# A change to a kernel

A Trainium2 kernel in raw Bass. Each change is traced through the code before it is run; then its result is given, and at the end why.

## The inputs

From the reference program:

~~~python
D_MODEL = 1024
BATCH = 1
SEQ = 512
DEPTH = 2
N_EVEN = (DEPTH + 1) // 2
N_ODD = DEPTH // 2
A_HEADS = 8
A_HEAD_DIM = 64
IDX_HEADS = 4
IDX_DIM = 64
TOPK_MAX = 256
Q_BLOCK = 128
B_HEADS = 4
B_DK = 64
B_DV = 128
GLA_RANK = 16
GLA_TAU = 16.0
GLA_CHUNK = 64
C_WIDTH = D_MODEL
CONV_WIDTH = 31
REL_BUCKETS = 32
REL_MAX_EXACT = 16
REL_MAX_DIST = 128
EPS = 1e-6
A_W = A_HEADS * A_HEAD_DIM
B_KW = B_HEADS * B_DK
B_VW = B_HEADS * B_DV
EVEN_SPLIT = [A_W, A_W, A_W, A_W,
              IDX_HEADS * IDX_DIM, IDX_DIM, IDX_HEADS,
              B_KW, B_KW, B_VW, B_VW, GLA_RANK]
EVEN_COLS = int(sum(EVEN_SPLIT))
ODD_SPLIT = [C_WIDTH, C_WIDTH, C_WIDTH]
ODD_COLS = int(sum(ODD_SPLIT))
MIX_W = A_W + B_VW
kernel_name = "hybrid_dsa_gla_conformer_block"
_drawn_inputs = setup_inputs
def setup_inputs(seed: int = 0) -> dict:
    key = jax.random.key(seed)
    ks = jax.random.split(key, 20)
    f32 = jnp.float32
    nrm = lambda k, shape, s: jax.random.normal(k, shape, f32) * s
    return {
        "x": nrm(ks[0], (BATCH, SEQ, D_MODEL), 1.0),
        "rel_bias": nrm(ks[1], (REL_BUCKETS, A_HEADS), 0.5),
        "norm_even": 1.0 + nrm(ks[2], (N_EVEN, D_MODEL), 0.02),
        "w_in_even": nrm(ks[3], (N_EVEN, D_MODEL, EVEN_COLS), D_MODEL ** -0.5),
        "w_gla_lr": nrm(ks[4], (N_EVEN, GLA_RANK, B_KW), GLA_RANK ** -0.5),
        "b_gla_lr": nrm(ks[5], (N_EVEN, B_KW), 0.1),
        "gla_norm": 1.0 + nrm(ks[6], (N_EVEN, B_DV), 0.02),
        "w_out_even": nrm(ks[7], (N_EVEN, MIX_W, D_MODEL), MIX_W ** -0.5),
        "norm_odd": 1.0 + nrm(ks[8], (N_ODD, D_MODEL), 0.02),
        "w_in_odd": nrm(ks[9], (N_ODD, D_MODEL, ODD_COLS), D_MODEL ** -0.5),
        "conv_w": nrm(ks[10], (N_ODD, CONV_WIDTH, C_WIDTH), CONV_WIDTH ** -0.5),
        "conv_b": nrm(ks[11], (N_ODD, C_WIDTH), 0.02),
        "conv_ln_g": 1.0 + nrm(ks[12], (N_ODD, C_WIDTH), 0.02),
        "conv_ln_b": nrm(ks[13], (N_ODD, C_WIDTH), 0.02),
        "w_out_odd": nrm(ks[14], (N_ODD, C_WIDTH, D_MODEL), C_WIDTH ** -0.5),
        "norm_f": 1.0 + nrm(ks[15], (D_MODEL,), 0.02),
    }
def setup_inputs(seed=0):
    import zlib
    import numpy as np
    out = dict(_drawn_inputs(seed))
    spreads = {}
    factors = {'norm_even': 2.949,
     'b_gla_lr': 2.97,
     'gla_norm': 6.568,
     'norm_odd': 6.336,
     'conv_b': 4.409,
     'conv_ln_g': 7.643,
     'conv_ln_b': 8.0,
     'norm_f': 2.864}
    for name, (base, spread) in spreads.items():
        noise = np.random.default_rng([zlib.crc32(name.encode()), seed]).standard_normal(out[name].shape)
        drawn = base * np.exp(spread * noise) if base else spread * noise
        out[name] = __import__('jax').numpy.asarray(drawn.astype(out[name].dtype))
    for name, factor in factors.items():
        out[name] = (out[name] * factor).astype(out[name].dtype)
    return out
~~~

## The kernel

This version passes the check below. Parts that the changes do not touch are left out, as marked.

~~~python
from contextlib import ExitStack
import concourse.bass as bass
from concourse import mybir
F32 = mybir.dt.float32
F32R = mybir.dt.float32r
BF16 = mybir.dt.bfloat16
I32 = mybir.dt.int32
U8 = mybir.dt.uint8
ALU = mybir.AluOpType
ACT = mybir.ActivationFunctionType
AX = mybir.AxisListType
P = 128
D = 1024
S = 512
KC = D // P
TB = S // P
EPS = 1e-6
AH, AD = 8, 64
IH, ID = 4, 64
BH, DK, DV = 4, 64, 128
RANK = 16
TAU = 16.0
# ... lines 23 to 29 stand in the diff
C_QA, C_KA, C_VA, C_GA = 0, 512, 1024, 1536
C_QI = 2048
C_KI = C_QI + IH * ID
C_WI = C_KI + ID
C_QB = C_WI + IH
# ... lines 35 to 38 left out
M_KI = ID + RANK + IH
B_FIRST = (4, 5, 6, 7, 0, 1, 2, 3)
def bucket_starts():
    import math
    first = {}
    for d in range(S):
# ... lines 45 to 50 left out
def plan_slots():
# ... lines 52 to 54 left out
    s = [a("e", C_QI),
         ("a", (0,), [(0, "e", C_KI, ID), (ID, "e", C_LR, RANK), (ID + RANK, "e", C_WI, IH)]),
         a("e", C_QB), a("e", C_KB)]
    s += b("e", C_VB, up)
    s += [a("e", C_QA), a("e", C_QA + 256), a("e", C_KA), a("e", C_KA + 256)]
    s += b("e", C_VA, up) + b("e", C_GB, up) + b("e", C_GA, up)
# ... lines 61 to 67 stand in the diff
                 norm_odd, w_in_odd, conv_w, conv_b, conv_ln_g, conv_ln_b, w_out_odd, norm_f, out):
    SLOTS = plan_slots()
    NS = len(SLOTS)
    WSRC = {"e": w_in_even[0], "oe": w_out_even[0], "o": w_in_odd[0], "oo": w_out_odd[0]}
    S_VB, S_QA, S_KA, S_VA, S_GB, S_GA, S_OE, S_ODD, S_OO = 4, 6, 8, 10, 12, 14, 16, 20, 32
    FIRST, evac_by = {}, []
    CHUNK, GATE = {}, {}
    for j, (kind, ks, pieces) in enumerate(SLOTS):
        if kind == "a":
            FIRST[j] = len(evac_by)
            if S_ODD <= j < S_OO:
                c0 = pieces[0][2]
                if c0 < D:
                    CHUNK[j] = c0 // P
# ... lines 82 to 87 left out
        elif j % 2 == 0:
            FIRST[j] = FIRST[j + 1] = len(evac_by)
            evac_by += ["residual" if j >= S_OE else "act"] * TB
    def evacs_through(g, who):
        return sum(1 for e in evac_by[:g + 1] if e == who)
# ... lines 93 to 97 left out
    with ctx:
        def sb(name, shape, dt=F32):
            return ctx.enter_context(nc.sbuf_tensor(name, shape, dt))
        def sem(name):
            return ctx.enter_context(nc.semaphore(name))
# ... lines 103 to 105 left out
        hT_hi = sb("hT_hi", [P, KC, S], F32R)
        hT_lo = sb("hT_lo", [P, KC, S], F32R)
# ... lines 108 to 110 left out
        r_qa = sb("r_qa", [P, 2048])
        r_ka = sb("r_ka", [P, 2048])
        r_va = sb("r_va", [P, 2048])
        r_vb = sb("r_vb", [P, 2048])
        r_qkb = sb("r_qkb", [P, 2048])
# ... lines 116 to 120 left out
        ones = sb("ones", [P, P])
        level_mask = sb("level_mask", [P, 6, P], U8)
        NROW = CW + 5
        pvec = sb("pvec", [P, KC, NROW])
# ... lines 125 to 127 left out
        w_lr = sb("w_lr", [ID + RANK, BH * DK])
        lwT = sb("lwT", [M_KI, S])
# ... lines 130 to 146 left out
        qaT = r_qa[:].rearrange("p (c t) -> p c t", c=4)
        kaT = r_ka[:].rearrange("p (c t) -> p c t", c=4)
        va = r_va[:].rearrange("p (t d) -> p t d", t=TB)
        vb = r_vb[:].rearrange("p (t d) -> p t d", t=TB)
        qbT = r_qkb[:, 0:1024]
        kbT = r_qkb[:, 1024:2048]
        gate_a = r_qkb[:].rearrange("p (t d) -> p t d", t=TB)
        gate_b = vb
        qiT = r_qa[:, 0:1024].rearrange("p (c t) -> p c t", c=2)
        kiT = r_qa[:, 1024:1536]
        relu_b = [r_ka[:, 512 * i:512 * i + 512] for i in range(4)]
        score = {tb: r_va[:, o:o + P * (tb + 1)] for tb, o in ((1, 0), (2, 256), (3, 640))}
# ... lines 159 to 166 left out
        iota_i = r_vb[:, 0:128].bitcast(I32)
        iota_p = r_vb[:, 128:256].bitcast(I32)
        ixor = r_vb[:, 256:384].bitcast(I32)
        ixor_up = r_vb[:, 384:512].bitcast(I32)
        ishift = r_vb[:, 512:640].bitcast(I32)
        bias_rev = r_vb[0:AH, 1024:1664]
# ... lines 173 to 175 left out
        sq_b = [r_g[:, 3072 + 512 * i:3584 + 512 * i] for i in (0, 1)]
        conv_y = lambda c: (r_oa if c < 4 else r_ob)[:, 512 * (c % 4):512 * (c % 4) + 512]
        PADW = S + CW - 1
        upad = [r_va[:, 576 * i:576 * i + PADW] for i in range(3)]
        sgl = [r_vb[:, 512 * i:512 * i + 512] for i in (0, 1)]
# ... lines 181 to 190 stand in the diff
        ROW_NE, ROW_NO, ROW_CB, ROW_LG, ROW_LB = CW, CW + 1, CW + 2, CW + 3, CW + 4
        def hx(tb, c):
            return (oa if c < 4 else ob)[:, tb, P * (c % 4):P * (c % 4) + P]
        bank = [ctx.enter_context(nc.psum_tensor(f"bank{i}", [P, 512], F32)) for i in range(8)]
        x_in = [sem(f"x_in{t}") for t in range(TB)]
# ... lines 196 to 207 left out
        half_squares = sem("half_squares")
# ... lines 209 to 219 left out
        group_done = sem("group_done")
        act_emptied = sem("act_emptied")
        dve_emptied = sem("dve_emptied")
        ki_ready = sem("ki_ready")
        ki_twice = sem("ki_twice")
# ... lines 225 to 254 left out
        pv_done = sem("pv_done")
        oa_emptied = sem("oa_emptied")
        gates_silu = sem("gates_silu")
        u_ready = sem("u_ready")
        conv_done = sem("conv_done")
# ... lines 260 to 266 stand in the diff
        lndiag_ready = sem("lndiag_ready")
        lnrstd_wide = sem("lnrstd_wide")
        topk_step = sem("topk_step")
# ... lines 270 to 275 stand in the diff
        mixed_b = sem("mixed_b")
        mixed_a = sem("mixed_a")
        scaled = sem("scaled")
        ln_silu = sem("ln_silu")
        m_ready = sem("m_ready")
# ... lines 281 to 290 left out
        for s_, its in ITEM_STEP.items():
# ... lines 292 to 298 left out
        def wait_slot_used(eng, j):
            if SLOTS[j][0] == "a":
                eng.wait_ge(group_done, FIRST[j] + (1 if j == 1 else 2))
            elif j % 2:
                eng.wait_ge(group_done, FIRST[j] + TB)
            else:
# ... lines 305 to 310 stand in the diff
            x_rows = x[0].rearrange("(t p) d -> t p d", p=P)
            sp.dma_start(x_t[:, 0, :], x_rows[0]).then_inc(x_in[0], 16)
            sp.dma_start(param_rows[0:CW, :], conv_w[0]).then_inc(params_in, 16)
            for r, v in ((ROW_NE, norm_even), (ROW_NO, norm_odd), (ROW_CB, conv_b), (ROW_LG, conv_ln_g),
                         (ROW_LB, conv_ln_b)):
                sp.dma_start(param_rows[r:r + 1, :], v).then_inc(params_in, 16)
            sp.dma_start(small_rows[0:2, :], b_gla_lr[0].rearrange("(a n) -> a n", a=2)).then_inc(params_in, 16)
            sp.dma_start(small_rows[2:3, :], gla_norm).then_inc(params_in, 16)
            sp.dma_start(w_lr[ID:ID + RANK, :], w_gla_lr[0]).then_inc(params_in, 16)
            for t in range(1, TB):
                sp.dma_start(x_t[:, t, :], x_rows[t]).then_inc(x_in[t], 16)
            def load(j):
                kind, ks, pieces = SLOTS[j]
                if j >= 2:
                    sp.wait_ge(lo_ready, j - 1)
                for at, m, c0, n in pieces:
                    if kind == "a":
                        dst = w_raw[j % 2][:].rearrange("p (k n) -> p k n", k=KC)[:, :, at:at + n]
                        src = WSRC[m].rearrange("(k p) n -> p k n", p=P)[:, :, c0:c0 + n]
                    else:
                        dst = w_raw[j % 2][:].rearrange("p (k n) -> p k n", k=4)
                        src = WSRC[m].rearrange("(k p) n -> p k n", p=P)[:, ks[0]:ks[0] + 4, c0:c0 + n]
                    sp.dma_start(dst, src).then_inc(raw_in[j % 2], 16)
            load(0)
            sp.dma_start(rel_rows[:], rel_bias.rearrange("b h -> h b"),
# ... lines 336 to 356 stand in the diff
            for t in range(TB):
                for half in range(2):
                    cols = slice(512 * half, 512 * half + 512)
                    sp.wait_ge(y_ready, 2 * t + half + 1)
                    sp.dma_start(out_rows[t][:, cols], x_t[:, t, cols]).then_inc(out_done, 16)
            sp.wait_ge(out_done, 16 * 2 * TB)
        @block.gpsimd
        def _(pool):
# ... lines 365 to 369 left out
            def affine(dst, src, op, fill, step, mult):
                return nc.gpsimd.affine_select(out=dst, in_=src, compare_op=op, fill=fill, base=0,
                                               pattern=[[step, P]], channel_multiplier=mult)
            link(nc.gpsimd.memset(ident[:], 0.0))
            link(affine(ident[:], ident[:], ALU.not_equal, 1.0, -1, 1))
            nc.gpsimd.memset(ones[:], 1.0).then_inc(pool_const, 1)
# ... lines 376 to 406 left out
            def diff(it):
# ... lines 408 to 418 left out
                nb = D // (2 * it)
                dv = dst.rearrange("p (b c) -> p b c", c=2 * it)
                bv = bsum.rearrange("p (b c) -> p b c", c=2 * it)
                ref = bv[:, :, it - 1:it].to_broadcast([P, nb, it])
# ... lines 423 to 437 stand in the diff
                    split_lo(s_ + 2)
                if s_ == 2:
                    for n, tb in enumerate((1, 2, 3)):
                        pool.wait_ge(score_step, IH * (n + 1))
                        diag = score[tb][:, P * tb:P * tb + P]
                        affine(diag, diag, ALU.is_ge, HIDDEN, -1, 1).then_inc(causal_ready, 1)
                for it in ITEM_STEP.get(s_ + 1, []):
                    diff(it)
                if s_ == 12:
                    rsqrt(0, 16, ob_var, 1, ob_rstd)
# ... lines 448 to 461 stand in the diff
                    for c in range(KC):
                        pool.wait_ge(hT_hi_ready, 3 * KC + c + 1)
                        nc.gpsimd.tensor_tensor(hT_lo[:, c, :], m_f32[c % 4], hT_hi[:, c, :].bitcast(F32),
                                                ALU.subtract).then_inc(hT_ready, 1)
# ... lines 466 to 468 left out
        def _(act):
# ... lines 470 to 474 left out
            def split_hi(j):
# ... lines 476 to 482 left out
                nc.scalar.activation(v(w_hi[j % 3]), v(w_raw[j % 2]), ACT.Copy).then_inc(hi_ready, 1)
            def hT_high(rnd, order, bank_of, scale):
                for n, c in enumerate(order):
                    act.wait_ge(hT_in_bank, KC * rnd + n + 1)
                    nc.scalar.activation(hT_hi[:, c, :], bank[bank_of(n)][:], ACT.Copy,
                                         scale=scale(c)).then_inc(hT_hi_ready, 1)
            def empty(g, dst, rows=P, scale=1.0, func=ACT.Copy):
                act.wait_ge(group_done, g + 1)
                nc.scalar.activation(dst, bank[g % 4][0:rows, :], func, scale=scale).then_inc(act_emptied, 1)
            for t in range(TB):
# ... lines 493 to 495 left out
                nc.scalar.activation(junk, x_t[:, t, :], ACT.Square, accum_out=stat[:, t:t + 1]).then_inc(squares, 1)
            split_hi(0)
            act.wait_ge(pvec_ready, 2)
            hT_high(0, range(KC), lambda n: n, lambda c: pvec[:, c, ROW_NE:ROW_NE + 1])
            split_hi(1)
            def exps(it):
                n = ITEM_NO[it]
                act.wait_ge(diff_ready, 2 * (n + 1))
                nc.scalar.activation(lin[n % 4], lin[n % 4], ACT.Exp, scale=1.0 / TAU).then_inc(exp_ready, 1)
            def soft(n):
# ... lines 506 to 509 left out
                nc.scalar.activation(prob[n % 2][:, 0:w], logit[n % 2][:, 0:w], ACT.Exp, bias=neg_max[:, n:n + 1],
                                     accum_out=row_sum[:, n:n + 1]).then_inc(prob_ready, 1)
            for s_ in range(S_OE):
                if s_ + 2 < NS:
                    split_hi(s_ + 2)
                g = FIRST[s_]
                if s_ == 0:
                    empty(g, qiT[:, 0, :])
                    empty(g + 1, qiT[:, 1, :])
                elif s_ == 1:
                    act.wait_ge(group_done, g + 1)
                    nc.scalar.activation(kiT[0:ID, :], bank[g % 4][0:ID, :], ACT.Copy).then_inc(ki_ready, 1)
                    nc.scalar.activation(lwT[ID:M_KI, :], bank[g % 4][ID:M_KI, :], ACT.Copy).then_inc(act_emptied, 1)
                elif s_ == 2:
                    empty(g, qbT[:, 0:S], scale=DK ** -0.5)
                    act.wait_ge(wi_T, 1)
                    nc.scalar.activation(wi[:], bank[6][:, 0:TB * (RANK + IH)].rearrange(
                        "p (t c) -> p t c", t=TB)[:, :, RANK:], ACT.Copy,
                        scale=ID ** -0.5 * IH ** -0.5).then_inc(wi_ready, 1)
                    n = 0
                    for tb in (1, 2, 3):
                        for h in range(IH):
# ... lines 532 to 535 left out
                            nc.scalar.activation(relu_b[n % 4][:, 0:w], bank[4 + n % 2][:, 0:w],
                                                 ACT.Relu).then_inc(relu_ready, 1)
                            n += 1
                    empty(g + 1, qbT[:, S:], scale=DK ** -0.5)
                    act.wait_ge(z_added, 2)
                    link(nc.scalar.activation(lin[1], lin[0], ACT.Abs))
                    link(nc.scalar.activation(lin[1], lin[1], ACT.Exp, scale=-1.0))
                    nc.scalar.activation(lin[1], lin[1], ACT.Ln, bias=1.0).then_inc(softplus, 1)
                elif s_ == 3:
                    empty(g, kbT[:, 0:S])
                    empty(g + 1, kbT[:, S:])
                    act.wait_ge(bsum_ready, 1)
                    nc.scalar.activation(q_dec, bsum, ACT.Exp, scale=1.0 / TAU).then_inc(exp_ready, 1)
                elif s_ == S_VB + 1:
                    act.wait_ge(table_in, 16 * AH)
                    act.wait_ge(masks_ready, 1)
                    for t in range(TB):
                        empty(g + t, vb[:, t, :])
                    exps("k")
                elif S_QA <= s_ < S_VA:
# ... lines 556 to 561 left out
                    empty(g, dst[:, c, :], scale=sc)
                    if its:
                        exps(its[0])
                    empty(g + 1, dst[:, c + 1, :], scale=sc)
                    for it in its[1:]:
                        exps(it)
                elif s_ == S_VA + 1:
                    act.wait_ge(mask_ready, 3)
                    for t in range(TB):
                        empty(g + t, va[:, t, :])
                    for t in range(TB):
# ... lines 573 to 575 left out
                        nc.scalar.activation(sq_b[t % 2], ob[:, t, :], ACT.Square).then_inc(ob_squared, 1)
                    soft(0)
                elif s_ >= ATT_S0:
                    for u in range(TB):
# ... lines 580 to 584 left out
                        if s_ == S_GB + 1:
                            if u == 0:
                                act.wait_ge(fill_done, len(FILLS))
                            empty(g + u, gate_b[:, u, :])
                        if s_ == S_GA + 1 and u < TB - 1:
                            empty(g + u, gate_a[:, u, :])
                    if s_ == S_GB + 1:
                        act.wait_ge(act_emptied, evacs_through(FIRST[S_GB] + 3, "act"))
                        nc.scalar.activation(r_vb[:], r_vb[:], ACT.Silu).then_inc(gates_silu, 1)
            act.wait_ge(act_emptied, evacs_through(FIRST[S_GA] + 2, "act"))
            nc.scalar.activation(gate_a[:, 0:TB - 1, :], gate_a[:, 0:TB - 1, :], ACT.Silu).then_inc(gates_silu, 1)
            empty(FIRST[S_GA] + TB - 1, gate_a[:, TB - 1, :], func=ACT.Silu)
            wait_slot_used(act, S_OE - 1)
            hT_high(1, B_FIRST, mixed_bank, lambda c: 1.0 if c < 4 else pb3[:, 2:3])
            def row_squares(base, n0):
                for half in range(2):
                    for t in range(TB):
                        act.wait_ge(dve_emptied, base + TB * half + t + 1)
                        n = TB * half + t
                        if n0 + n:
                            act.wait_ge(half_squares, n0 + n)
                        nc.scalar.activation(sq_junk[:, 0:512], x_t[:, t, 512 * half:512 * half + 512], ACT.Square,
                                             accum_out=half_sq[:, n:n + 1]).then_inc(half_squares, 1)
            for s_ in range(S_OE, S_ODD):
                split_hi(s_ + 2)
            row_squares(0, 0)
# ... lines 611 to 637 stand in the diff
                if s_ in CHUNK:
                    c = CHUNK[s_]
                    if c >= 2:
                        act.wait_ge(taps_done, c - 1)
                    for k in range(PE_TAPS):
                        nc.scalar.activation(tap_diag[c % 2][k], ident[:], ACT.Copy,
                                             scale=pvec[:, c, k:k + 1]).then_inc(diag_ready, 1)
                    if c >= 2:
# ... lines 646 to 663 stand in the diff
                                     bias=pvec[:, c, ROW_LB:ROW_LB + 1]).then_inc(ln_silu, 1)
                if c >= 1:
                    act.wait_ge(m_ready, c)
                    nc.scalar.activation(hT_hi[:, c - 1, :], m_f32[(c - 1) % 4], ACT.Copy).then_inc(hT_hi_ready, 1)
            act.wait_ge(m_ready, KC)
            nc.scalar.activation(hT_hi[:, KC - 1, :], m_f32[(KC - 1) % 4], ACT.Copy).then_inc(hT_hi_ready, 1)
            for s_ in range(S_OO, NS - 2):
# ... lines 671 to 673 left out
        def _(dve):
# ... lines 675 to 679 left out
            def scale_rows(t, count):
                dve.wait_ge(rstd_ready, count)
                nc.vector.tensor_scalar(oa[:, t, :], x_t[:, t, 0:512], rstd[:, t:t + 1], None, ALU.mult)
                nc.vector.tensor_scalar(ob[:, t, :], x_t[:, t, 512:], rstd[:, t:t + 1], None,
                                        ALU.mult).then_inc(normed, 1)
            def row_variance(t, n0):
                dve.wait_ge(half_squares, n0 + t + 1)
                link(nc.vector.tensor_scalar(stat[:, t:t + 1], half_sq[:, t:t + 1], 1.0 / D, EPS, ALU.mult, ALU.add))
                dve.wait_ge(half_squares, n0 + TB + t + 1)
                nc.vector.scalar_tensor_tensor(out=stat[:, t:t + 1], in0=half_sq[:, TB + t:TB + t + 1], scalar=1.0 / D,
                                               in1=stat[:, t:t + 1], op0=ALU.mult, op1=ALU.add).then_inc(var_ready, 1)
            def hT_low(rnd, order, bank_of, scale):
                for n, c in enumerate(order):
                    dve.wait_ge(hT_hi_ready, KC * rnd + n + 1)
                    nc.vector.scalar_tensor_tensor(
                        out=hT_lo[:, c, :], in0=bank[bank_of(n)][:], scalar=scale(c),
                        in1=hT_hi[:, c, :].bitcast(F32), op0=ALU.mult, op1=ALU.subtract).then_inc(hT_ready, 1)
            dve.wait_ge(params_T, 2)
            nc.vector.tensor_copy(pvec[:], bank[0][:, 0:KC * NROW].rearrange(
                "p (c r) -> p c r", c=KC)).then_inc(pvec_ready, 1)
            nc.vector.tensor_copy(pb3[:, 0:3], bank[1][:, 0:3]).then_inc(pvec_ready, 1)
            for t in range(TB + 1):
                if t < TB:
                    dve.wait_ge(squares, t + 1)
                    nc.vector.tensor_scalar(stat[:, t:t + 1], stat[:, t:t + 1], 1.0 / D, EPS, ALU.mult,
                                            ALU.add).then_inc(var_ready, 1)
# ... lines 706 to 708 left out
            hT_low(0, range(KC), lambda n: n, lambda c: pvec[:, c, ROW_NE:ROW_NE + 1])
            dve.wait_ge(rel_in, 16)
            starts = bucket_starts() + [S]
            for b in range(NB):
                lo_d, hi_d = starts[b], starts[b + 1]
                last = nc.vector.tensor_copy(bias_rev[:, S - hi_d:S - lo_d],
                                             rel_rows[:, b:b + 1].to_broadcast([AH, hi_d - lo_d]))
            link(last)
            nc.vector.memset(bias_rev[:, S:S + P], 0.0).then_inc(rev_ready, 1)
# ... lines 718 to 724 left out
            for i in range(2):
                dve.wait_ge(z_done, i + 1)
                nc.vector.tensor_scalar(lin[0][:, S * i:S * i + S], bank[7][:], pb3[:, i:i + 1], None,
                                        ALU.add).then_inc(z_added, 1)
            dve.wait_ge(wi_ready, 1)
            n = 0
            for tb in (1, 2, 3):
                w = P * (tb + 1)
                for h in range(IH):
                    dve.wait_ge(relu_ready, n + 1)
                    if h == 0:
                        ins = nc.vector.tensor_scalar(score[tb], relu_b[n % 4][:, 0:w], wi[:, tb, 0:1], None, ALU.mult)
                    else:
                        dve.wait_ge(score_step, n)
                        ins = nc.vector.scalar_tensor_tensor(out=score[tb], in0=relu_b[n % 4][:, 0:w],
                                                             scalar=wi[:, tb, h:h + 1], in1=score[tb],
                                                             op0=ALU.mult, op1=ALU.add)
# ... lines 742 to 763 left out
            def topk_masks():
                dve.wait_ge(topk_step, 6 * ROUNDS)
                for tb in (1, 2, 3):
                    w = P * (tb + 1)
                    nc.vector.tensor_scalar(neg_mask[:, MASK_AT[tb]:MASK_AT[tb] + w], score[tb],
                                            0.5 * (HIDDEN + TAKEN), NEG, ALU.is_gt, ALU.mult).then_inc(mask_ready, 1)
# ... lines 770 to 775 left out
            nc.vector.tensor_tensor(q_dec, q_dec, qbT, ALU.mult).then_inc(operand_ready, 1)
            def operand(it):
# ... lines 778 to 780 left out
                if it == "k":
                    nc.vector.tensor_tensor(v, v, kbT, ALU.mult).then_inc(operand_ready, 1)
# ... lines 783 to 785 left out
                nc.vector.tensor_tensor(vv[:, :, it:], vv[:, :, it:], qv[:, :, it:],
                                        ALU.mult).then_inc(operand_ready, 1)
# ... lines 788 to 846 left out
            for t in range(TB):
                dve.wait_ge(ob_squared, t + 1)
                nc.vector.tensor_reduce(stat[:, 4 * t:4 * t + 4], sq_b[t % 2].rearrange("p (h e) -> p h e", h=BH),
                                        AX.X, ALU.add).then_inc(ob_summed, 1)
            def logits(n):
# ... lines 852 to 856 left out
                nc.vector.tensor_tensor_reduce(out=logit[n % 2][:, 0:w], in0=bank[4 + n % 2][:, 0:w],
                                               in1=bias_tab[:, h, S - w:S], scale=1.0, scalar=-3.0e38, op0=ALU.add,
                                               op1=ALU.max, accum_out=row_max[:, n:n + 1]).then_inc(logit_ready, 1)
                dve.wait_ge(logit_ready, n + 1)
                nc.vector.tensor_scalar(neg_max[:, n:n + 1], row_max[:, n:n + 1], -1.0, None,
                                        ALU.mult).then_inc(max_ready, 1)
            def empty_oa(tb):
# ... lines 864 to 866 left out
                nc.vector.tensor_tensor(oa[:, tb, :].rearrange("p (h d) -> p h d", h=AH),
                                        bank[7][:].rearrange("p (h d) -> p h d", h=AH), inv,
                                        ALU.mult).then_inc(oa_emptied, 1)
            dve.wait_ge(table_in, 16 * AH)
            logits(0)
            for n in range(NSTEP):
# ... lines 873 to 878 left out
                nc.vector.tensor_copy(probT[n % 2][:, 0:w], bank[6][:, 0:w]).then_inc(probT_ready, 1)
                if n % AH == 0 and n:
                    empty_oa(n // AH - 1)
                if n == 2:
                    dve.wait_ge(ob_summed, TB)
                    nc.vector.tensor_scalar(stat[:], stat[:], 1.0 / DV, EPS, ALU.mult, ALU.add).then_inc(ob_var, 1)
                if n == 20:
                    dve.wait_ge(gates_silu, 1)
                    nc.vector.tensor_tensor(r_ob[:], r_ob[:], r_vb[:], ALU.mult).then_inc(mixed_b, 1)
                if n == 6:
                    dve.wait_ge(ob_rstd, 1)
                    g16 = r_ob[:].rearrange("p (g e) -> p g e", e=DV)
                    link(nc.vector.tensor_tensor(g16, g16, rstd[:].unsqueeze(2).to_broadcast([P, 16, DV]), ALU.mult))
            dve.wait_ge(gates_silu, 2)
            dve.wait_ge(oa_emptied, TB - 1)
            nc.vector.tensor_tensor(oa[:, 0:TB - 1, :], oa[:, 0:TB - 1, :], gate_a[:, 0:TB - 1, :],
                                    ALU.mult).then_inc(mixed_a, 1)
            empty_oa(TB - 1)
            dve.wait_ge(oa_emptied, TB)
            dve.wait_ge(act_emptied, evacs_through(FIRST[S_GA] + TB - 1, "act"))
            nc.vector.tensor_tensor(oa[:, TB - 1, :], oa[:, TB - 1, :], gate_a[:, TB - 1, :],
                                    ALU.mult).then_inc(mixed_a, 1)
            hT_low(1, B_FIRST, mixed_bank, lambda c: 1.0 if c < 4 else pb3[:, 2:3])
            def residual(s0, variance, scaled_rows):
                for half in range(2):
                    for t in range(TB):
                        g = FIRST[s0 + 2 * half] + t
                        dve.wait_ge(group_done, g + 1)
                        xs = x_t[:, t, 512 * half:512 * half + 512]
                        nc.vector.tensor_tensor(xs, bank[g % 4][:], xs, ALU.add).then_inc(dve_emptied, 1)
# ... lines 909 to 913 left out
            hT_low(2, range(KC), lambda n: 4 + n % 4, lambda c: pvec[:, c, ROW_NO:ROW_NO + 1])
            for i in range(3):
                ins = nc.vector.memset(upad[i][:, 0:CW - 1], 0.0)
            link(ins)
            chunk_slots = sorted(CHUNK, key=lambda j: CHUNK[j])
# ... lines 919 to 924 stand in the diff
            taps = list(range(FIRST_TAP, CW))
            n_first = (len(taps) + 1) // 2
# ... lines 927 to 945 stand in the diff
                    if c < KC:
# ... lines 947 to 953 stand in the diff
                nc.vector.scalar_tensor_tensor(out=conv_y(c), in0=bank[7][:], scalar=-1.0 / D, in1=conv_y(c),
                                               op0=ALU.mult, op1=ALU.add).then_inc(centred, 1)
            dve.wait_ge(lnvar_done, 1)
            nc.vector.tensor_scalar(ln_var[:], bank[4][:, 0:TB], 1.0 / D, EPS, ALU.mult, ALU.add).then_inc(lnvar_ready, 1)
            dve.wait_ge(lnrstd_ready, 1)
            for t in range(TB):
# ... lines 960 to 967 stand in the diff
                if c >= 1:
                    dve.wait_ge(ln_silu, c)
                    if c >= 5:
                        dve.wait_ge(hT_ready, 3 * KC + c - 4)
                    nc.vector.tensor_tensor(m_f32[(c - 1) % 4], conv_y(c - 1), gate_s(c - 1), ALU.mult).then_inc(m_ready, 1)
            dve.wait_ge(nf_in, 16)
            def final_rows(t):
                dve.wait_ge(rstd_ready, 2 * TB + t + 1)
                for half in range(2):
                    cols = slice(512 * half, 512 * half + 512)
                    nc.vector.scalar_tensor_tensor(out=x_t[:, t, cols], in0=x_t[:, t, cols], scalar=rstd[:, t:t + 1],
                                                   in1=nf_row[:, cols], op0=ALU.mult, op1=ALU.mult).then_inc(y_ready, 1)
            residual(S_OO, lambda t: row_variance(t, 2 * TB), final_rows)
        @block.tensor
        def _(pe):
            pe.wait_ge(pool_chain, 2)
            pe.wait_ge(params_in, 16 * 9)
            for c in range(KC):
                ins = nc.tensor.transpose(bank[0][:, NROW * c:NROW * c + NROW], param_rows[0:NROW, P * c:P * c + P],
                                          ident[0:NROW, 0:NROW])
            ins.then_inc(params_T, 1)
            nc.tensor.transpose(bank[1][:, 0:3], small_rows[:], ident[0:3, 0:3]).then_inc(params_T, 1)
            def transpose_rows(rnd, order, ready, bank_of, reuse):
                for first in (0, 4):
                    for t in range(TB):
                        for n in range(first, first + 4):
# ... lines 994 to 996 left out
                            ins = nc.tensor.transpose(bank[bank_of(n)][:, P * t:P * t + P], hx(t, order[n]), ident[:])
# ... lines 998 to 1001 left out
            def bank_free(g):
# ... lines 1003 to 1005 left out
                if evac_by[g - 4] == "act":
                    pe.wait_ge(act_emptied, evacs_through(g - 4, "act"))
                elif evac_by[g - 4] == "val":
                    pe.wait_ge(u_ready, evacs_through(g - 4, "val"))
                else:
                    pe.wait_ge(dve_emptied, evacs_through(g - 4, "residual"))
            def slot_ready(j):
                pe.wait_ge(lo_ready, j + 1)
            def group_a(j, i, hT_round=None, between=None):
                g = FIRST[j] + i
                bank_free(g)
                m = M_KI if j == 1 else P
                wh = w_hi[j % 3][:].rearrange("p (k n) -> p k n", k=KC)
                wl = w_lo[j % 3][:].rearrange("p (k n) -> p k n", k=KC)
                passes = ((wh, hT_hi), (wh, hT_lo), (wl, hT_hi))
                if j == 0 and i == 0:
                    order = [(k, q) for k in range(KC) for q in (0, 1)] + [(k, 2) for k in range(KC)]
                else:
                    order = [(k, q) for k in range(KC) for q in range(3)]
                for n, (k, q) in enumerate(order):
                    if hT_round is not None and q == 0:
                        pe.wait_ge(hT_ready, KC * hT_round + k + 1)
                    if j == 0 and i == 0 and (k, q) == (0, 2):
                        pe.wait_ge(lo_ready, 1)
                    if between is not None and n == 3 * KC // 2:
                        between()
                    w, h = passes[q]
                    ins = nc.tensor.matmul(bank[g % 4][0:m, :], w[:, k, P * i:P * i + m], h[:, k, :],
                                           start=(n == 0), stop=(n == 3 * KC - 1))
                ins.then_inc(group_done, 1)
            def unit_b(j, t, part=(0, 4), hT_round=None):
                g = FIRST[j] + t
# ... lines 1038 to 1043 left out
                for i in range(*part):
                    k = ks[i]
                    if hT_round is not None:
                        pe.wait_ge(hT_ready, KC * hT_round + (i if first else 4 + i) + 1)
# ... lines 1048 to 1050 left out
                if part[1] == 4:
                    if final:
                        ins.then_inc(group_done, 1)
# ... lines 1054 to 1062 left out
            pe.wait_ge(act_emptied, 3)
# ... lines 1064 to 1070 left out
            pe.wait_ge(ki_twice, 16)
            n = 0
            for tb in (1, 2, 3):
                for h in range(IH):
# ... lines 1075 to 1077 left out
                    nc.tensor.matmul(bank[4 + n % 2][:, 0:P * (tb + 1)], qiT[p0:p0 + 64, h // 2, P * tb:P * tb + P],
                                     kiT[p0:p0 + 64, 0:P * (tb + 1)], start=True, stop=True).then_inc(idx_done, 1)
# ... lines 1080 to 1139 left out
            def qk(n):
                tb, h = divmod(n, AH)
                w, p0 = P * (tb + 1), 64 * (h % 2)
                if n == 0:
                    pe.wait_ge(fill_emptied, len(FILLS))
                    pe.wait_ge(act_emptied, evacs_through(FIRST[S_VA] - 1, "act"))
                if n >= 2:
                    pe.wait_ge(logit_ready, n - 1)
                b = bank[4 + n % 2][:, 0:w]
# ... lines 1149 to 1154 left out
            def prob_transpose(n):
# ... lines 1156 to 1159 left out
                for i in range(tb + 1):
                    ins = nc.tensor.transpose(bank[6][:, P * i:P * i + P], prob[n % 2][:, P * i:P * i + P], ident[:])
                ins.then_inc(probT_done, 1)
            def pv(n):
                tb, h = divmod(n, AH)
                pe.wait_ge(probT_ready, n + 1)
                if n == 0:
                    pe.wait_ge(act_emptied, evacs_through(FIRST[S_VA] + 3, "act"))
                if h == 0 and tb:
                    pe.wait_ge(oa_emptied, tb)
                for i in range(tb + 1):
                    ins = nc.tensor.matmul(bank[7][:, AD * h:AD * h + AD], probT[n % 2][:, P * i:P * i + P],
                                           va[:, i, AD * h:AD * h + AD], start=(i == 0), stop=(i == tb))
                ins.then_inc(pv_done, 1)
            for s_ in range(3, S_OE):
                slot_ready(s_)
                if SLOTS[s_][0] == "a":
                    for half in range(2):
                        group_a(s_, half)
# ... lines 1179 to 1197 left out
            pe.wait_ge(act_emptied, evacs_through(FIRST[S_OE] - 1, "act"))
# ... lines 1199 to 1205 left out
            for s_ in range(S_OE, S_ODD):
                slot_ready(s_)
                for t in range(TB):
                    unit_b(s_, t, hT_round=1 if s_ < S_OE + 2 and t == 0 else None)
            transpose_rows(2, range(KC), lambda n, t: pe.wait_ge(normed, TB + t + 1), lambda n: 4 + n % 4, True)
            def pe_taps(c):
# ... lines 1212 to 1218 stand in the diff
                ins.then_inc(taps_done, 1)
            def ln_sum(c):
                pe.wait_ge(conv_done, c + 1)
# ... lines 1222 to 1243 stand in the diff
                                       start=True, stop=True)
            ins.then_inc(lnrstd_wide, 1)
            for s_ in range(S_OO, NS):
                slot_ready(s_)
                for t in range(TB):
                    unit_b(s_, t, hT_round=3 if s_ < S_OO + 2 and t == 0 else None)
# ... lines 1250 to 1269 left out
~~~

## The check

Each version is built for the chip and then run in the instruction-level simulator with its race detector on. The run must end, and the outputs must be finite and agree with the reference within bounds. A version can fail by a data race, a semaphore race, a deadlock, NaN or inf, wrong values, a read of memory that it has not written, or a refusal by the build. The simulator fills memory that was never written with NaN and refuses most reads of bytes that still belong to an earlier tile.

## Change 1, to the kernel above

~~~diff
--- before.py
+++ after.py
@@ -23,7 +23,7 @@
 TOPK = min(256, S // 4)
 CW = 31
 NB, MAXEX, MAXD = 32, 16, 128
-PE_TAPS, POOL_TAPS = 2, 6
+PE_TAPS, POOL_TAPS = 3, 5
 NEG = -1.0e30
 HIDDEN = -2.0e38
 TAKEN = -3.0e38
@@ -61,7 +61,7 @@
     s += b("oe", 0, B_FIRST) + b("oe", 512, B_FIRST)
     vg = lambda c: ("a", (0,), [(0, "o", c * P, P), (P, "o", D + c * P, P)])
     gate = lambda n: a("o", 2 * D + n * 256)
-    s += [vg(0), vg(1), gate(0), vg(2), vg(3), gate(1), vg(4), vg(5), gate(2), vg(6), vg(7), gate(3)]
+    s += [vg(c) for c in range(KC)] + [gate(n) for n in range(4)]
     s += b("oo", 0, up) + b("oo", 512, up)
     return s
 def hybrid_trunk(nc, x, rel_bias, norm_even, w_in_even, w_gla_lr, b_gla_lr, gla_norm, w_out_even,
@@ -181,10 +181,10 @@
         m_f32 = [r_g[:, 512 * i:512 * i + 512] for i in range(4)]
         prod = [r_g[:, 1024 + 512 * i:1536 + 512 * i] for i in range(3)]
         pool_acc = [r_g[:, 2560 + 512 * i:3072 + 512 * i] for i in range(3)]
-        tap_diag = [[r_vb[:, 1536 + P * (PE_TAPS * i + k):1536 + P * (PE_TAPS * i + k + 1)]
+        tap_diag = [[r_vb[:, 1024 + P * (PE_TAPS * i + k):1024 + P * (PE_TAPS * i + k + 1)]
                      for k in range(PE_TAPS)] for i in range(2)]
         ln_diag = r_vb[:, 1024:1024 + S]
-        ln_sq = [r_qkb[:, 512 * i:512 * i + 512] for i in (0, 1)]
+        ln_sq = [(r_qkb if c < 4 else r_va)[:, 512 * (c % 4):512 * (c % 4) + 512] for c in range(KC)]
         gate_s = lambda c: (r_qa if c < 4 else r_ka)[:, 512 * (c % 4):512 * (c % 4) + 512]
         nf_row = r_att[:, 0:D]
         sq_junk = r_att[:, D:2 * D]
@@ -260,7 +260,6 @@
         mean_done = sem("mean_done")
         centred = sem("centred")
         lnsq_ready = sem("lnsq_ready")
-        lnsq_used = sem("lnsq_used")
         lnvar_done = sem("lnvar_done")
         lnvar_ready = sem("lnvar_ready")
         lnrstd_ready = sem("lnrstd_ready")
@@ -270,6 +269,7 @@
         diag_ready = sem("diag_ready")
         taps_done = sem("taps_done")
         prod_ready = sem("prod_ready")
+        sum_begun = sem("sum_begun")
         pool_added = sem("pool_added")
         dve_taps_done = sem("dve_taps_done")
         tap_step = sem("tap_step")
@@ -305,6 +305,7 @@
                 eng.wait_ge(half_used, sum(1 for i in range(0, j + 1, 2) if SLOTS[i][0] == "b"))
         def mixed_bank(n):
             return (FIRST[S_OE] + n) % 4 if n < 4 else n
+        JOB = {S_ODD + 1 + (10 * c) // (KC - 1): c for c in range(KC)}
         block = ctx.enter_context(nc.Block())
         @block.sync
         def _(sp):
@@ -336,21 +337,20 @@
                          allow_slow_non_contiguous=True).then_inc(rel_in, 16)
             load(1)
             for j in range(2, NS):
-                if j == 3:
+                if j == 4:
+                    sp.wait_ge(ki_ready, 1)
+                    sp.dma_start(kiT[ID:2 * ID, :], kiT[0:ID, :]).then_inc(ki_twice, 16)
                     sp.wait_ge(rev_ready, 1)
                     sp.wait_ge(normed, TB)
                     for h in range(AH):
                         row = bias_rev[h:h + 1, 127:127 + S]
                         src = bass.AP(row.tensor, row.offset, [list(row.ap[0]), [-1, P], [1, S]])
                         sp.dma_start(bias_tab[:, h, :], src).then_inc(table_in, 16)
-                if j == 4:
-                    sp.wait_ge(ki_ready, 1)
-                    sp.dma_start(kiT[ID:2 * ID, :], kiT[0:ID, :]).then_inc(ki_twice, 16)
                 if j == S_OE + 2:
                     sp.wait_ge(logit_ready, NSTEP)
                     sp.dma_start(x_t, x[0].rearrange("(t p) d -> p t d", p=P)).then_inc(x_again, 16)
                 if j == S_ODD + 4:
-                    sp.wait_ge(group_done, FIRST[S_ODD])
+                    sp.wait_ge(half_squares, 2 * TB)
                     sp.dma_start(nf_row, norm_f.rearrange("(a n) -> a n", a=1).to_broadcast([P, D])).then_inc(nf_in, 16)
                 load(j)
             out_rows = out[0].rearrange("(t p) d -> t p d", p=P)
@@ -423,15 +423,16 @@
                 nc.gpsimd.tensor_tensor(dv[:, :, 0:it], ref, bv[:, :, 0:it], ALU.subtract).then_inc(diff_ready, 1)
                 nc.gpsimd.tensor_tensor(dv[:, :, it:], bv[:, :, it:], ref, ALU.subtract).then_inc(diff_ready, 1)
             def add_products(c):
-                for k in range(1, POOL_TAPS):
-                    pool.wait_ge(prod_ready, POOL_TAPS * c + k + 1)
-                    if k > 1:
-                        pool.wait_ge(pool_added, (POOL_TAPS - 1) * c + k - 1)
-                    n = (POOL_TAPS - 1) * c + k - 1
+                for k in range(POOL_TAPS):
+                    n = POOL_TAPS * c + k
+                    pool.wait_ge(sum_begun, c + 1)
+                    pool.wait_ge(prod_ready, n + 1)
+                    if k:
+                        pool.wait_ge(pool_added, n)
                     nc.gpsimd.tensor_tensor(pool_acc[c % 3], pool_acc[c % 3], prod[n % 3], ALU.add).then_inc(pool_added, 1)
             def finish_conv(c):
                 pool.wait_ge(dve_taps_done, c + 1)
-                pool.wait_ge(pool_added, (POOL_TAPS - 1) * (c + 1))
+                pool.wait_ge(pool_added, POOL_TAPS * (c + 1))
                 nc.gpsimd.tensor_tensor(conv_y(c), conv_y(c), pool_acc[c % 3], ALU.add).then_inc(conv_done, 1)
             for s_ in range(NS):
                 if s_ + 2 < NS:
@@ -448,14 +449,12 @@
                 if s_ == S_OE + 3:
                     for t in range(TB):
                         rsqrt(t, t + 1, var_ready, TB + t + 1, rstd_ready)
-                if s_ in CHUNK:
-                    if CHUNK[s_] >= 1:
-                        add_products(CHUNK[s_] - 1)
-                    if CHUNK[s_] >= 3:
-                        finish_conv(CHUNK[s_] - 3)
+                if s_ in JOB:
+                    add_products(JOB[s_])
+                    if JOB[s_] >= 2:
+                        finish_conv(JOB[s_] - 2)
                 if s_ == S_OO - 1:
-                    add_products(KC - 1)
-                    for c in range(KC - 3, KC):
+                    for c in range(KC - 2, KC):
                         finish_conv(c)
                     pool.wait_ge(lnvar_ready, 1)
                     nc.gpsimd.tensor_tensor(rstd[:, 0:TB], ln_var[:], minus_half[:, 0:TB], ALU.pow).then_inc(lnrstd_ready, 1)
@@ -611,27 +610,21 @@
             wait_slot_used(act, S_ODD - 1)
             hT_high(2, range(KC), lambda n: 4 + n % 4, lambda c: pvec[:, c, ROW_NO:ROW_NO + 1])
             def products(c):
-                act.wait_ge(u_ready, c + 1)
+                if c >= 3:
+                    act.wait_ge(conv_done, c - 2)
+                act.wait_ge(taps_done, c + 1)
+                nc.scalar.activation(pool_acc[c % 3], bank[4 + c % 3][:], ACT.Identity,
+                                     bias=pvec[:, c, ROW_CB:ROW_CB + 1]).then_inc(sum_begun, 1)
                 for k in range(POOL_TAPS):
-                    tap = PE_TAPS + k
-                    src = upad[c % 3][:, tap:tap + S]
-                    if k == 0:
-                        if c >= 3:
-                            act.wait_ge(conv_done, c - 2)
-                        nc.scalar.activation(pool_acc[c % 3], src, ACT.Identity, scale=pvec[:, c, tap:tap + 1],
-                                             bias=pvec[:, c, ROW_CB:ROW_CB + 1]).then_inc(prod_ready, 1)
-                    else:
-                        n = (POOL_TAPS - 1) * c + k - 1
-                        if n >= 3:
-                            act.wait_ge(pool_added, n - 2)
-                        nc.scalar.activation(prod[n % 3], src, ACT.Copy,
-                                             scale=pvec[:, c, tap:tap + 1]).then_inc(prod_ready, 1)
+                    tap, n = PE_TAPS + k, POOL_TAPS * c + k
+                    if n >= 3:
+                        act.wait_ge(pool_added, n - 2)
+                    nc.scalar.activation(prod[n % 3], upad[c % 3][:, tap:tap + S], ACT.Copy,
+                                         scale=pvec[:, c, tap:tap + 1]).then_inc(prod_ready, 1)
             def centre_squares():
                 for c in range(KC):
                     act.wait_ge(centred, c + 1)
-                    if c >= 2:
-                        act.wait_ge(lnsq_used, c - 1)
-                    nc.scalar.activation(ln_sq[c % 2], conv_y(c), ACT.Square).then_inc(lnsq_ready, 1)
+                    nc.scalar.activation(ln_sq[c], conv_y(c), ACT.Square).then_inc(lnsq_ready, 1)
             for s_ in range(S_ODD, S_OO):
                 split_hi(s_ + 2)
                 g = FIRST[s_]
@@ -646,18 +639,18 @@
                         act.wait_ge(u_ready, c - 1)
                     act.wait_ge(group_done, g + 2)
                     nc.scalar.activation(sgl[c % 2], bank[(g + 1) % 4][:], ACT.Sigmoid).then_inc(act_emptied, 1)
-                    if c >= 1:
-                        products(c - 1)
+                    if s_ in JOB:
+                        products(JOB[s_])
                 else:
+                    if s_ in JOB:
+                        products(JOB[s_])
                     c = GATE[s_]
-                    empty(g, gate_s(c))
-                    if s_ == S_OO - 1:
-                        products(KC - 1)
-                        centre_squares()
-                    empty(g + 1, gate_s(c + 1))
-            act.wait_ge(act_emptied, evacs_through(FIRST[S_OO] - 1, "act"))
-            nc.scalar.activation(r_qa[:], r_qa[:], ACT.Silu).then_inc(gates_silu, 1)
-            nc.scalar.activation(r_ka[:], r_ka[:], ACT.Silu).then_inc(gates_silu, 1)
+                    empty(g, gate_s(c), func=ACT.Silu)
+                    if s_ < S_OO - 1:
+                        empty(g + 1, gate_s(c + 1), func=ACT.Silu)
+            centre_squares()
+            empty(FIRST[S_OO - 1] + 1, gate_s(KC - 1), func=ACT.Silu)
+            wait_slot_used(act, S_OO - 1)
             for c in range(KC):
                 act.wait_ge(scaled, c + 1)
                 nc.scalar.activation(conv_y(c), conv_y(c), ACT.Silu, scale=pvec[:, c, ROW_LG:ROW_LG + 1],
@@ -919,6 +912,8 @@
             def glu(c):
                 g = FIRST[chunk_slots[c]]
                 dve.wait_ge(act_emptied, evacs_through(g + 1, "act"))
+                if c >= 3:
+                    dve.wait_ge(prod_ready, POOL_TAPS * (c - 2))
                 nc.vector.tensor_tensor(upad[c % 3][:, CW - 1:PADW], bank[g % 4][:], sgl[c % 2],
                                         ALU.mult).then_inc(u_ready, 1)
             FIRST_TAP = PE_TAPS + POOL_TAPS
@@ -927,19 +922,20 @@
             tap_no = {}
             count = [0]
             def tap(c, i):
-                acc = bank[4 + c % 3][:]
-                k = taps[i]
+                acc, k = conv_y(c), taps[i]
+                src, w = upad[c % 3][:, k:k + S], pvec[:, c, k:k + 1]
                 if i == 0:
-                    dve.wait_ge(taps_done, c + 1)
+                    dve.wait_ge(u_ready, c + 1)
+                    ins = nc.vector.tensor_scalar(acc, src, w, None, ALU.mult)
                 else:
                     dve.wait_ge(tap_step, tap_no[c, i - 1])
-                nc.vector.scalar_tensor_tensor(
-                    out=acc if i < len(taps) - 1 else conv_y(c), in0=upad[c % 3][:, k:k + S],
-                    scalar=pvec[:, c, k:k + 1], in1=acc, op0=ALU.mult,
-                    op1=ALU.add).then_inc(tap_step if i < len(taps) - 1 else dve_taps_done, 1)
+                    ins = nc.vector.scalar_tensor_tensor(out=acc, in0=src, scalar=w, in1=acc, op0=ALU.mult, op1=ALU.add)
                 if i < len(taps) - 1:
+                    ins.then_inc(tap_step, 1)
                     count[0] += 1
                     tap_no[c, i] = count[0]
+                else:
+                    ins.then_inc(dve_taps_done, 1)
             glu(0)
             for c in range(KC + 1):
                 for i in range(n_first):
@@ -947,7 +943,7 @@
                         tap(c, i)
                     if c and n_first + i < len(taps):
                         tap(c - 1, n_first + i)
-                    if i == n_first // 2 and c + 1 < KC:
+                    if i == (n_first // 2 if c else n_first - 1) and c + 1 < KC:
                         glu(c + 1)
             dve.wait_ge(mean_done, 1)
             for c in range(KC):
@@ -960,8 +956,7 @@
                 ins = nc.vector.tensor_scalar(ln_diag[:, P * t:P * t + P], ident[:], rstd[:, t:t + 1], None, ALU.mult)
             ins.then_inc(lndiag_ready, 1)
             dve.wait_ge(lnrstd_wide, 1)
-            dve.wait_ge(gates_silu, 4)
-            wait_slot_used(dve, S_OO - 1)
+            dve.wait_ge(act_emptied, evacs_through(FIRST[S_OO] - 1, "act"))
             for c in range(KC + 1):
                 if c < KC:
                     nc.vector.tensor_tensor(conv_y(c), conv_y(c), bank[5][:], ALU.mult).then_inc(scaled, 1)
@@ -1212,7 +1207,7 @@
                 pe.wait_ge(diag_ready, PE_TAPS * (c + 1))
                 pe.wait_ge(u_ready, c + 1)
                 if c >= 3:
-                    pe.wait_ge(dve_taps_done, c - 2)
+                    pe.wait_ge(sum_begun, c - 2)
                 for k in range(PE_TAPS):
                     ins = nc.tensor.matmul(bank[4 + c % 3][:], tap_diag[c % 2][k], upad[c % 3][:, k:k + S],
                                            start=(k == 0), stop=(k == PE_TAPS - 1))
@@ -1222,22 +1217,23 @@
                 ins = nc.tensor.matmul(bank[7][:], ones[:], conv_y(c), start=(c == 0), stop=(c == KC - 1))
                 if c == KC - 1:
                     ins.then_inc(mean_done, 1)
+            def square_sums():
+                for c in range(KC):
+                    pe.wait_ge(lnsq_ready, c + 1)
+                    for t in range(TB):
+                        ins = nc.tensor.matmul(bank[4][:, t:t + 1], ln_sq[c][:, P * t:P * t + P], ones[:, 0:1],
+                                               start=(c == 0 and t == 0), stop=(c == KC - 1), skip_group_check=True)
+                ins.then_inc(lnvar_done, 1)
             for s_ in range(S_ODD, S_OO):
                 slot_ready(s_)
-                group_a(s_, 0, hT_round=2 if s_ == S_ODD else None)
-                if s_ in CHUNK and CHUNK[s_]:
-                    pe_taps(CHUNK[s_] - 1)
                 if s_ == S_OO - 1:
-                    pe_taps(KC - 1)
+                    pe.wait_ge(sum_begun, KC)
                     for c in range(KC):
                         ln_sum(c)
-                group_a(s_, 1)
-            for c in range(KC):
-                pe.wait_ge(lnsq_ready, c + 1)
-                for t in range(TB):
-                    ins = nc.tensor.matmul(bank[4][:, t:t + 1], ln_sq[c % 2][:, P * t:P * t + P], ones[:, 0:1],
-                                           start=(c == 0 and t == 0), stop=(c == KC - 1), skip_group_check=True)
-                ins.then_inc(lnsq_used if c < KC - 1 else lnvar_done, 1)
+                group_a(s_, 0, hT_round=2 if s_ == S_ODD else None)
+                if s_ - S_ODD in range(1, KC + 1):
+                    pe_taps(s_ - S_ODD - 1)
+                group_a(s_, 1, between=square_sums if s_ == S_OO - 1 else None)
             pe.wait_ge(lndiag_ready, 1)
             for t in range(TB):
                 ins = nc.tensor.matmul(bank[5][:, P * t:P * t + P], ones[:], ln_diag[:, P * t:P * t + P],
~~~

### Trace

1. Hunks in order.
- `PE_TAPS, POOL_TAPS = 3, 5`: tap split.
- Slot plan: eight `vg` slots, then four gate slots.
- `tap_diag` starts at r_vb column 1024; `ln_sq` becomes eight buffers over r_qkb and r_va.
- `lnsq_used` removed, `sum_begun` added, `JOB` added.
- SP: table DMAs move to j == 4 behind the ki copy; the nf_row wait becomes `half_squares` 8.
- Pool: `add_products`, `finish_conv` and their schedule.
- ACT: `products` starts `pool_acc` from banks 4 to 6; `centre_squares` drops its wait; gates get Silu at evacuation.
- DVE: `glu` gains a wait; taps accumulate in `conv_y`; the final wait changes.
- PE: tap bank reuse by `sum_begun`; `ln_sum` and `square_sums` move.

2. Tap cover. PE does k = 0..2, products `PE_TAPS + k` = 3..7, and DVE `range(FIRST_TAP, CW)` = 8..30, 23 taps. That is 31 in all, each once. The conv bias enters once, in the Identity activation. `n_first` = 12, so the second half is 11 taps.

3. Slots. S_ODD = 20 and S_OO = 32; chunk c is slot 20 + c and the gates are 28..31. `CHUNK` follows from `pieces[0][2]`. The lines building `GATE` are left out. JOB is {21:0, 22:1, 23:2, 25:3, 26:4, 28:5, 29:6, 31:7}.

4. `tap_diag` covers 1024 + 128·6 = 1792, inside r_vb's 2048, clear of `sgl` (0..1023). `ln_diag` overlaps it, but is written after `lnrstd_ready`, which follows mean_done and every PE tap. Reuse of a diag half waits `taps_done` c-1, exactly the matmuls of chunk c-2.

5. `ln_sq[4..7]` covers r_va, where `upad` lives. Can a square overwrite a pad still being read? The first write waits `centred`, after `mean_done`, after conv_done 8. conv_done 8 waits dve_taps_done and all `pool_added`, hence all products, and products wait `taps_done`. All three readers are finished. `ln_sq[0..3]` covers `gate_a`, last read for `mixed_a`, before the odd layer's data exist. With one buffer per c, dropping `lnsq_used` loses nothing.

6. SP at j == 4. ki_ready needs slot 1 and rev_ready comes after `hT_low(0)` with rel_in; slots 0 to 3 are already loaded, so neither needs load(4). Readers of the table keep `table_in, 16 * AH`, all eight DMAs. PE keeps `ki_twice, 16`.

7. nf_row. half_squares 8 means ACT saw dve_emptied 8, which DVE issues after group_done of slots 16..19. This is at least as strong as the old wait and needs nothing from slot 24, so SP gets past it. A later second round only raises the same ACT-owned count.

8. First odd trips. Slot 20: ACT makes the diags and sigmoid 0; DVE `glu(0)` gives u_ready 1. Slot 21: PE does group 0, pe_taps(0) with diag_ready 3, then group 1; ACT does sigmoid 1 and then products(0): taps_done 1, bank 4 to pool_acc[0], sum_begun 1, three products free, the fourth waits pool_added 1. Pool reaches add_products(0) at s_ = 21 after split_lo(23), whose hi half ACT issued first. DVE issues glu(1) at i = 11 of c = 0; sigmoid 1 precedes products(0) on ACT.

9. Middle trip. `glu(3)` overwrites upad[0], waiting prod_ready 5, the five products of chunk 0, themselves after taps_done 1. DVE finished `tap(0,22)` one loop earlier. At slot 24 pe_taps(3) reuses bank 4 after sum_begun 1, when ACT has read it. At slot 25 products(3) needs conv_done 1, given by finish_conv(0) at Pool's slot 23, and taps_done 4 from slot 24. pe_taps(4) in slot 25 needs glu(4), prod_ready 10: products(1), slot 22.

10. Can the sparse JOB table deadlock? Slot 26: pe_taps(5) needs glu(5), prod_ready 15, products(2), slot 23. Slot 27: glu(6), prod_ready 20, products(3), slot 25. Slot 28: pe_taps(7) needs glu(7), prod_ready 25, products(4), slot 26, and sum_begun 5, the same. products(5) in slot 28 needs conv_done 3: finish_conv(2), Pool slot 26. products(6): conv_done 4, Pool slot 28. products(7): conv_done 5, Pool slot 29. Each of these dependencies points back to an earlier slot, so they close no cycle.

11. Pool sums. n = 5c + k; a product slot n % 3 is rewritten after `pool_added` n-2, so addition n-3 is done. pool_acc reuse waits conv_done c-2, which is finish of c-3. finish_conv now waits 5(c+1), matching five additions. At slot 31 it runs finish 5, then 6 and 7.

12. DVE taps. Tap 0 overwrites `conv_y`, so no unwritten value is read; later taps wait `tap_step` at their own predecessor. The last tap increments only dve_taps_done and is not counted in tap_no. `conv_y` reuses oa/ob columns that PE transposed before slot 20's matmuls, and u_ready follows those.

13. Slot 31. PE waits sum_begun 8 before `ln_sum`; ACT gives it before needing slot 31's groups. Then group 0 runs, ACT empties it and starts `centre_squares`; PE enters group 1 and calls square_sums at n = 12. The squares need centred, DVE needs mean_done, both already issued earlier, so the pause inside the group ends. square_sums writes bank 4, freed by sum_begun 8, while the open group sits in one of banks 0..3. The PSUM page of the Trainium skill confines `first_mm` clearing to one bank, so the open partial sum survives. In bank 4 only the first matmul starts; the other columns find cleared bits and overwrite.

14. The tail. Bank 5 is free by sum_begun 8. DVE scales conv_y after lnrstd_wide, which follows lnvar_done and so all square reads. Its act_emptied wait covers all Silu gates, including the last one. DVE lost `wait_slot_used`, but writes only conv_y and m_f32; hT_hi is guarded by ACT's `wait_slot_used(act, S_OO - 1)`, and Pool's hT_lo follows hT_hi_ready.

15. Operands. ACT reading PSUM into SBUF with an SBUF bias is legal; Pool touches SBUF only. Every new count has one incrementing engine. The riskiest access is ACT's ln_sq write over upad, closed by `act.wait_ge(centred, c + 1)`; next is the square sums inside group 31, closed by separate banks. No fault found; the forecast is a pass, with the left-out lines as residual risk.

Verdict before the run: it passes the check (chance of passing: 88 in 100).

### Result

The version passed the check.

## Why change 1 passed

A near version deadlocked:

~~~text
DeadlockException: Deadlock detected!
simulate(): machine quiescent with 18 timeline(s) still parked — deadlock:
  core 0 I-1141: parked on SemWait { wait: SyncWait { sync_type: semaphore, id: 129, ant_name: Some("group_done"), wait_mode: sem_ge_imm, wait_value: Some(62), wait_reg: None }, receive_overhead_ns: 8 }
  core 0 I-163: parked on SemWait { wait: SyncWait { sync_type: semaphore, id: 190, ant_name: Some("y_ready"), wait_mode: sem_ge_imm, wait_value: Some(1), wait_reg: None }, receive_overhead_ns: 0 }
[cut]
~~~

From that version to this one:

~~~diff
--- before.py
+++ after.py
@@ -640,11 +640,13 @@
                     act.wait_ge(group_done, g + 2)
                     nc.scalar.activation(sgl[c % 2], bank[(g + 1) % 4][:], ACT.Sigmoid).then_inc(act_emptied, 1)
+                    if s_ in JOB:
+                        products(JOB[s_])
                 else:
+                    if s_ in JOB:
+                        products(JOB[s_])
                     c = GATE[s_]
                     empty(g, gate_s(c), func=ACT.Silu)
                     if s_ < S_OO - 1:
                         empty(g + 1, gate_s(c + 1), func=ACT.Silu)
-                if s_ in JOB:
-                    products(JOB[s_])
             centre_squares()
             empty(FIRST[S_OO - 1] + 1, gate_s(KC - 1), func=ACT.Silu)
~~~

The order is easiest to break in slot 31. There PE executes `pe.wait_ge(sum_begun, KC)` before `group_a(s_, 0, ...)`, and the eighth `sum_begun` comes from `products(7)`, since `JOB` maps slot 31 to chunk 7. ACT must therefore run that job before it waits for any group of slot 31. In the gate branch, `products(JOB[s_])` standing ahead of `empty(g, gate_s(c), func=ACT.Silu)` ensures this.

The near version ran the job after both branches. In slot 31 ACT first met `empty`, which waits `group_done` for `g + 1`. Adding up the evacuations gives `FIRST[31]` = 61, so that wait is for 62, the value in the message. PE could not produce group 61 without `sum_begun` 8, and ACT could not give it without group 61. The message does not name the engine of I-1141, but only this ACT wait fits the differing lines, so the tie is very likely. The `y_ready` 1 wait is SP's output store, stuck downstream.

The rule comes from the code: each engine meets its waits in program order, so a signal placed behind a wait cannot release that wait. In slots 28 and 29 the late placement was harmless, as PE's groups there do not need the same slot's job.

On a chip. No chip run of this version is shown, and a pass in the simulator leaves that open.

The trace in hindsight. The forecast was right. Step 13 decided it, with "ACT gives it before needing slot 31's groups", which is exactly the order that the near version reversed. Step 3 gives the job table and steps 8 to 10 trace the jobs through the other slots; their numbers recount correctly, including `JOB`, `prod_ready` 25 for glu(7) and `conv_done` 5 for products(7). The pass settles, for the simulator, the doubts about the pause inside the second group of slot 31 (step 15 calls it group 31), the eight `ln_sq` buffers and the sparse job table. The `GATE` construction and the body of `rsqrt` are left out, and step 3 says the former.

To carry over. When a wait is added on one engine ahead of a matmul group, check that the engine giving the signal reaches it before its own wait on that group, in the last slot above all.
